# A change to a kernel

A Trainium2 kernel in Tile for eight cores. Each change is traced through the code before it is run; then its result is given, and at the end why.

## The inputs

From the reference program:

~~~python
D_MODEL = 1024
BATCH = 1
SEQ = 2048
DEPTH = 1
D_INNER = 2 * D_MODEL
M_WIDTH = D_INNER // 2
M_HEADS = 4
M_DV = M_WIDTH // M_HEADS
M_DQK = M_DV // 2
M_QK = M_HEADS * M_DQK
M_CHUNK = 128
GATE_CAP = 15.0
S_WIDTH = D_INNER - M_WIDTH
S_HEADDIM = 64
S_HEADS = S_WIDTH // S_HEADDIM
S_GROUPS = 2
S_STATE = 128
S_CONV = 4
S_CHUNK = 128
S_CONV_CH = S_WIDTH + 2 * S_GROUPS * S_STATE
EPS = 1e-6
IN_SIZES = (M_QK, M_QK, M_WIDTH, M_HEADS, M_HEADS, M_WIDTH, M_WIDTH, S_WIDTH, S_CONV_CH, S_HEADS)
D_IN_PROJ = sum(IN_SIZES)
SPLIT_POINTS = tuple(int(p) for p in np.cumsum(IN_SIZES)[:-1])
kernel_name = "hymba_mlstm_ssd_parallel_heads"
_first_inputs = setup_float32
~~~

The reference program's inputs, by name, type and shape, before any split over the cores:

~~~text
x: bfloat16 [1, 2048, 1024]
norm_w: bfloat16 [1, 1024]
w_in: bfloat16 [1, 1024, 6680]
b_igate: bfloat16 [1, 4]
b_fgate: bfloat16 [1, 4]
conv_w: bfloat16 [1, 1536, 4]
conv_b: bfloat16 [1, 1536]
dt_bias: bfloat16 [1, 16]
a_log: bfloat16 [1, 16]
d_skip: bfloat16 [1, 16]
mlstm_norm_w: bfloat16 [1, 1024]
ssd_norm_w: bfloat16 [1, 1024]
w_out: bfloat16 [1, 2048, 1024]
final_norm_w: bfloat16 [1024]
~~~

## The kernel

This version passes the check below.

~~~python
from contextlib import nullcontext
from concourse import bass, mybir
from concourse.libnrt import (
    PhysicalAddress,
    get_dma_mask_from_physical,
    logical_to_physical_core_id,
)
F32 = mybir.dt.float32
BF = mybir.dt.bfloat16
HF = mybir.dt.float16
ALU = mybir.AluOpType
AF = mybir.ActivationFunctionType
ET = mybir.EngineType
P = 128
D = 1024
EPS = 1e-6
T = 256
GROUPS = [list(range(8))]
def input_shard_spec():
    return {"x": (None, ("core_a", "core_b", "hbm"), None)}
def kernel(tc, ins, outs):
    nc = tc.nc
    out = outs[0]
    x, w_in, w_out = ins["x"], ins["w_in"], ins["w_out"]
    pid_v = nc.vector.partition_id()
    with (
        tc.sbuf_pool(name="cst", bufs=1) as cst,
        tc.sbuf_pool(name="wp", bufs=6) as wp,
        tc.sbuf_pool(name="big", bufs=1) as big,
        tc.sbuf_pool(name="tmp", bufs=2) as tmp,
        tc.psum_pool(name="pp", bufs=6) as pp,
        tc.psum_pool(name="ptr", bufs=1) as ptr,
        tc.psum_pool(name="psm", bufs=1) as psm,
    ):
        mid_pool = tc.sbuf_pool(name="mid", bufs=1)
        mid = mid_pool.__enter__()
        def bank():
            return pp.tile([P, 512], F32, name="pp")
        order0 = tc.manual_schedule(engines={ET.PE, ET.Activation, ET.SP, ET.DVE})
        order0.__enter__()
        nc.scalar.preload_act_table(AF.Exp)
        x_tok = big.tile([P, 2, D], BF, name="x_tok")
        for t in (1, 0):
            nc.sync.dma_start(out=x_tok[:, t, :], in_=x[0, t * P : (t + 1) * P, :])
        rows = cst.tile([8, P], BF, name="rows")
        cbr = cst.tile([12, P], BF, name="cbr")
        gb = cst.tile([P, 24], BF, name="gb")
        hb = cst.tile([P, 32], BF, name="hb")
        wg = cst.tile([P, 8, 24], BF, name="wg")
        cwr = cst.tile([12, P, 4], BF, name="cwr")
        fw = cst.tile([P, D], BF, name="fw")
        mwb = cst.tile([P, D], BF, name="mwb")
        swb = cst.tile([P, D], BF, name="swb")
        nc.scalar.dma_start(out=rows[0:8, :], in_=ins["norm_w"][0, :].rearrange("(k p) -> k p", p=P))
        def load_w(c0, parts=(slice(0, 8),), cols=(slice(0, 512),), after=None):
            w = wp.tile([P, 8, 512], BF, name="w")
            if after is not None:
                nc.vector.tensor_copy(w[:, 0, 0:1], after)
            for ks in parts:
                for cs in cols:
                    nc.sync.dma_start(
                        out=w[:, ks, cs],
                        in_=w_in[0, ks.start * P : ks.stop * P, c0 + cs.start : c0 + cs.stop].rearrange("(k p) n -> p k n", p=P),
                    )
            return w
        w_k = load_w(512, parts=(slice(0, 4), slice(4, 8)))
        nc.scalar.dma_start(out=wg[:, :, 0:8], in_=w_in[0, :, 2048:2056].rearrange("(k p) n -> p k n", p=P))
        nc.scalar.dma_start(out=wg[:, :, 8:24], in_=w_in[0, :, 6664:6680].rearrange("(k p) n -> p k n", p=P))
        for name, sl in (("b_igate", gb[:, 0:4]), ("b_fgate", gb[:, 4:8]), ("dt_bias", gb[:, 8:24])):
            nc.sync.dma_start(out=sl, in_=ins[name][0, :].partition_broadcast(P))
        w_v = [load_w(1024)]
        nc.sync.dma_start(out=hb[:, 0:16], in_=ins["a_log"][0, :].partition_broadcast(P))
        nc.sync.dma_start(out=cwr[:], in_=ins["conv_w"][0, :, :].rearrange("(k p) f -> k p f", p=P))
        nc.sync.dma_start(out=cbr[:], in_=ins["conv_b"][0, :].rearrange("(k p) -> k p", p=P))
        w_bc = load_w(6152)
        gm = big.tile([P, 2, D], BF, name="gm")
        warm = gm[:, 0, 0:512]
        nc.vector.memset(warm, 0.0)
        idf = cst.tile([P, P], F32, name="idf")
        nc.gpsimd.memset(idf[:], 0.0)
        nc.gpsimd.affine_select(out=idf[:], in_=idf[:], compare_op=ALU.not_equal, fill=1.0, base=0, pattern=[[-1, P]], channel_multiplier=1)
        idh = cst.tile([P, P], HF, name="idh")
        nc.gpsimd.tensor_copy(idh[:], idf[:])
        idb = cst.tile([P, P], BF, name="idb")
        nc.gpsimd.tensor_copy(idb[:], idf[:])
        ones = cst.tile([P, P], F32, name="ones")
        nc.vector.memset(ones[:], 1.0)
        onesb = cst.tile([P, 1], BF, name="onesb")
        nc.vector.memset(onesb[:], 1.0)
        mhalf = cst.tile([P, 4], F32, name="mhalf")
        nc.vector.memset(mhalf[:], -0.5)
        def rsqrt(o, i):
            nc.gpsimd.tensor_tensor(o, i, mhalf[:, 0 : o.shape[1]], ALU.pow)
        m8 = cst.tile([P, 8], F32, name="m8")
        nc.vector.memset(m8[:], 1.0)
        nc.vector.memset(m8[:, 0:1], 0.0)
        hmask = cst.tile([P, 1], F32, name="hmask")
        upper = cst.tile([P, P], F32, name="upper")
        nc.gpsimd.affine_select(out=upper[:], in_=ones[:], compare_op=ALU.is_ge, fill=0.0, base=0, pattern=[[1, P]], channel_multiplier=-1)
        def warm_up(n):
            p = bank()
            for _ in range(n):
                nc.tensor.matmul(p[:], lhsT=warm[:, 0:P], rhs=warm, start=True, stop=True)
        warm_up(10)
        xT = big.tile([P, 8, 264], HF, name="xT")
        xn = mid.tile([P, 2, D], HF, name="xn")
        ssx = cst.tile([P, 4], F32, name="ssx")
        rx = cst.tile([P, 4], F32, name="rx")
        nc.vector.memset(ssx[:], 1.0)
        ssb = cst.tile([P, 2], F32, name="ssb")
        for t in (1, 0):
            nc.scalar.activation(xn[:, t, 0:512], x_tok[:, t, 0:512], AF.Square, scale=1.0 / 32.0, accum_out=ssx[:, t : t + 1])
            nc.vector.scalar_tensor_tensor(xn[:, t, 512:D], x_tok[:, t, 512:D], 1.0 / 1024.0, x_tok[:, t, 512:D], ALU.mult, ALU.mult, accum_out=ssb[:, t : t + 1])
            nc.vector.tensor_scalar(rx[:, t : t + 1], ssx[:, t : t + 1], ssb[:, t : t + 1], EPS, ALU.add, ALU.add)
            rsqrt(rx[:, t : t + 1], rx[:, t : t + 1])
        for t in (1, 0):
            nc.vector.tensor_scalar(xn[:, t, :], x_tok[:, t, :], rx[:, t : t + 1], None, ALU.mult)
            if t == 1:
                prow = ptr.tile([P, 1024], BF, name="tr")
                nc.tensor.transpose(prow[:, 0:8], rows[0:8, :], idb[0:8, 0:8])
                nrm = cst.tile([P, 8], F32, name="nrm")
                nc.vector.tensor_copy(nrm[:], prow[:, 0:8])
        def halo_send():
            halo = mid.tile([P, 8, 3], HF, name="halo")
            nc.vector.tensor_copy(halo[:], xT[:, :, 256:259])
            with tc.collective(replica_groups=GROUPS, shared_outs=[halos[:]], sems=1) as cc:
                (rs,) = cc.sems
                inc = cc.remote_dma_broadcast_einops(halos[:], halo[:].rearrange("p k n -> p (k n)"), remote_sem=rs, repeat="R p f -> S p R f")
                cc.wait_inc(rs, inc, acquire=[halos[:]])
        halos = mid.tile([P, 8, 24], HF, name="halos")
        for t in (1, 0):
            tsl = slice(3 + t * P, 3 + (t + 1) * P)
            for k0, k1 in ((0, 5), (5, 8)):
                pt = bank()[:].bitcast(HF)
                for k in range(k0, k1):
                    nc.tensor.transpose(pt[:, (k - k0) * P : (k - k0 + 1) * P], xn[:, t, k * P : (k + 1) * P], idh[:])
                if k0 == 0:
                    nc.vector.tensor_tensor(
                        xT[:, 0:5, tsl],
                        pt[:, 0:640].rearrange("p (k n) -> p k n", k=5),
                        nrm[:, 0:5].unsqueeze(2).to_broadcast([P, 5, P]),
                        ALU.mult,
                    )
                else:
                    for k in range(5, 8):
                        nc.scalar.activation(xT[:, k, tsl], pt[:, (k - 5) * P : (k - 4) * P], AF.Copy, scale=nrm[:, k : k + 1])
            if t == 1:
                halo_send()
        def xt(k, t):
            return xT[:, k, 3 + t * P : 3 + (t + 1) * P]
        def proj_tok(w, t):
            p = bank()
            for k in range(8):
                nc.tensor.matmul(p[:], lhsT=xt(k, t), rhs=w[:, k, :], start=(k == 0), stop=(k == 7))
            return p
        xbcT = big.tile([P, 12, T], BF, name="xbcT")
        cb2 = cst.tile([P, 12], F32, name="cb2")
        cw2 = cst.tile([P, 4, 16], F32, name="cw2")
        def xbc_a(w, c0, c):
            p = bank()
            for k in range(8):
                nc.tensor.matmul(p[:, 0:259], lhsT=w[:, k, c0 : c0 + P], rhs=xT[:, k, 0:259], start=(k == 0), stop=(k == 7))
            acc = mid.tile([P, T], F32, name="acc", bufs=3)
            nc.scalar.activation(acc[:], p[:, 0:256], AF.Identity, bias=cb2[:, c : c + 1], scale=cw2[:, 0, c : c + 1])
            for f in range(1, 4):
                nc.vector.scalar_tensor_tensor(acc[:], p[:, f : f + 256], cw2[:, f, c : c + 1], acc[:], ALU.mult, ALU.add)
            return acc
        def xbc_b(acc, c):
            tc_ = mid.tile([P, T], F32, name="tc_", bufs=3)
            nc.scalar.activation(tc_[:], acc[:], AF.Tanh)
            nc.vector.scalar_tensor_tensor(xbcT[:, c, :], tc_[:], 1.0, acc[:], ALU.add, ALU.mult)
        def xbc_tile(w, c0, c):
            with tc.high_priority() if c >= 4 else nullcontext():
                xbc_b(xbc_a(w, c0, c), c)
        ktok = mid.tile([P, 2, 512], HF, name="ktok")
        kw = mid.tile([P, 2, 512], BF, name="kw")
        v = big.tile([P, 2, D], BF, name="v")
        qT = mid.tile([P, 4, T], HF, name="qT")
        def k_fin(t):
            nc.gpsimd.tensor_tensor(
                kw[:, t, :].rearrange("p (h n) -> p h n", h=4),
                ktok[:, t, :].rearrange("p (h n) -> p h n", h=4),
                kw_s[:, t, :].unsqueeze(2).to_broadcast([P, 4, P]),
                ALU.mult,
            )
        def v_unit(w, j, t):
            p = proj_tok(w, t)
            nc.scalar.copy(v[:, t, j * 512 : (j + 1) * 512], p[:])
        def q_unit(w, h):
            p = bank()
            for k in range(8):
                nc.tensor.matmul(p[:, 0:T], lhsT=w[:, k, h * P : (h + 1) * P], rhs=xT[:, k, 3:259], start=(k == 0), stop=(k == 7))
            nc.scalar.activation(qT[:, h, :], p[:, 0:T], AF.Copy, scale=float(P) ** -0.5)
        gz = big.tile([P, 2, D], BF, name="gz")
        def z_unit(w, j, t):
            p = proj_tok(w, t)
            tz = tmp.tile([P, 512], BF, name="tz")
            nc.scalar.activation(tz[:], p[:], AF.Tanh, scale=0.5)
            nc.vector.scalar_tensor_tensor(gm[:, t, j * 512 : j * 512 + 512], tz[:], 1.0, p[:], ALU.add, ALU.mult)
        def o_unit(w, j, t):
            js = slice(j * 512, (j + 1) * 512)
            p = proj_tok(w, t)
            to = tmp.tile([P, 512], BF, name="tz")
            nc.scalar.activation(to[:], p[:], AF.Tanh, scale=0.5)
            nc.vector.scalar_tensor_tensor(to[:], to[:], 1.0, mwb[:, js], ALU.add, ALU.mult)
            nc.vector.tensor_tensor(gm[:, t, js], to[:], gm[:, t, js], ALU.mult)
        def zs_unit(w, j, t):
            p = proj_tok(w, t)
            tz = tmp.tile([P, 512], BF, name="tz")
            nc.scalar.activation(tz[:], p[:], AF.Tanh, scale=0.5)
            nc.vector.scalar_tensor_tensor(gz[:, t, j * 512 : j * 512 + 512], tz[:], 1.0, p[:], ALU.add, ALU.mult)
        pg = psm.tile([P, 512], F32, name="sm")
        def gate_mm(t):
            for k in range(8):
                nc.tensor.matmul(pg[:, t * 24 : t * 24 + 24], lhsT=xt(k, t), rhs=wg[:, k, :], start=(k == 0), stop=(k == 7))
        p_k = [bank(), bank()]
        for hf in range(2):
            for t in (1, 0):
                for k in range(hf * 4, hf * 4 + 4):
                    nc.tensor.matmul(p_k[t][:], lhsT=xt(k, t), rhs=w_k[:, k, :], start=(k == 0), stop=(k == 7))
            if hf == 0:
                gate_mm(0)
                gate_mm(1)
        g0 = cst.tile([P, 2, 24], F32, name="g0")
        nc.vector.tensor_tensor(g0[:], pg[:, 0:48].rearrange("p (t c) -> p t c", t=2), gb[:].unsqueeze(1).to_broadcast([P, 2, 24]), ALU.add)
        th = cst.tile([P, 2, 8], F32, name="th")
        nc.scalar.activation(th[:], g0[:, :, 0:8], AF.Tanh, scale=1.0 / 15.0)
        e20 = cst.tile([P, 2, 20], F32, name="e20")
        nc.vector.tensor_scalar(e20[:, :, 0:4], th[:, :, 4:8], -15.0, None, ALU.mult)
        nc.vector.scalar_tensor_tensor(e20[:, :, 4:20], g0[:, :, 8:24], -1.0, g0[:, :, 8:24], ALU.mult, ALU.min)
        eA = cst.tile([P, 16], F32, name="eA")
        nc.scalar.activation(eA[:], hb[:, 0:16], AF.Exp)
        nc.scalar.activation(e20[:], e20[:], AF.Exp)
        l20 = cst.tile([P, 2, 20], F32, name="l20")
        nc.scalar.activation(l20[:], e20[:], AF.Ln, bias=1.0)
        dt = cst.tile([P, 2, 16], F32, name="dt")
        nc.vector.scalar_tensor_tensor(dt[:], g0[:, :, 8:24], 0.0, l20[:, :, 4:20], ALU.max, ALU.add)
        lndt = cst.tile([P, 2, 16], F32, name="lndt")
        nc.vector.tensor_scalar(lndt[:], dt[:], 1e-18, None, ALU.max)
        nc.scalar.activation(lndt[:], lndt[:], AF.Ln)
        tin = cst.tile([P, 2, 20], F32, name="tin")
        nc.vector.tensor_scalar(tin[:, :, 0:4], l20[:, :, 0:4], -1.0, None, ALU.mult)
        nc.vector.scalar_tensor_tensor(tin[:, :, 4:20], dt[:], -1.0, eA[:].unsqueeze(1).to_broadcast([P, 2, 16]), ALU.mult, ALU.mult)
        w_v.append(load_w(1536, after=tin[:, 0, 0:1]))
        nc.sync.dma_start(out=hb[:, 16:32], in_=ins["d_skip"][0, :].partition_broadcast(P))
        w_xs = [load_w(5128), None]
        for t in range(2):
            nc.scalar.copy(ktok[:, t, :], p_k[t][:])
        v_unit(w_v[0], 0, 0)
        pc = psm.tile([P, 512], F32, name="sm")
        tin2 = tin[:].rearrange("p t c -> p (t c)")
        nc.tensor.matmul(pc[:, 0:40], lhsT=upper[:], rhs=tin2, start=True, stop=True)
        nc.tensor.matmul(pc[:, 40:80], lhsT=ones[:], rhs=tin2, start=True, stop=True)
        cum = cst.tile([P, 4, 20], F32, name="cum")
        nc.vector.tensor_copy(cum[:], pc[:, 0:80].rearrange("p (a c) -> p a c", a=4))
        nc.vector.tensor_tensor(cum[:, 1:4:2, :], cum[:, 1:4:2, :], cum[:, 2, :].unsqueeze(1).to_broadcast([P, 2, 20]), ALU.add)
        u2 = cst.tile([P, 2, 4], F32, name="u2")
        u = u2[:]
        nc.vector.scalar_tensor_tensor(u, th[:, :, 0:4], 15.0, cum[:, 0:2, 0:4], ALU.mult, ALU.subtract)
        prow = ptr.tile([P, 1024], BF, name="tr")
        nc.tensor.transpose(prow[:, 0:12], cbr[:], idb[0:12, 0:12])
        for f in range(4):
            nc.tensor.transpose(prow[:, 64 + 16 * f : 76 + 16 * f], cwr[:, :, f], idb[0:12, 0:12])
        nc.vector.tensor_scalar(cb2[:], prow[:, 0:12], 0.5, None, ALU.mult)
        nc.vector.tensor_scalar(cw2[:, :, 0:12], prow[:, 64:128].rearrange("p (f c) -> p f c", f=4)[:, :, 0:12], 0.5, None, ALU.mult)
        nc.vector.tensor_copy(hmask[:], m8[:, bass.ds(pid_v, 1)])
        nc.vector.tensor_scalar(
            xT[:, :, 0:3],
            halos[:, bass.ds((pid_v + 7) % 8, 1), :].rearrange("p o (k n) -> p (o k) n", k=8),
            hmask[:],
            None,
            ALU.mult,
        )
        v_unit(w_v[0], 0, 1)
        prw = psm.tile([P, 512], F32, name="sm")
        for t in range(2):
            nc.tensor.transpose(prw[0:4, t * P : (t + 1) * P], u[:, t, :], idf[:])
        for t in range(2):
            nc.tensor.transpose(prw[0:16, T + t * P : T + (t + 1) * P], cum[:, t, 4:20], idf[:])
        R = cst.tile([4, T], F32, name="R")
        nc.vector.tensor_copy(R[:], prw[0:4, 0:T])
        Mr = cst.tile([4, T], F32, name="Mr")
        nc.vector.tensor_tensor_scan(Mr[:], R[:], R[:], -1e30, ALU.max, ALU.max)
        arow_s = cst.tile([16, 2, P], F32, name="arow_s")
        nc.vector.tensor_copy(arow_s[:].rearrange("p t n -> p (t n)"), prw[0:16, T : 2 * T])
        arow_d = tc.dram_tile([2, 16, P], F32, name="arow_d")
        nc.sync.dma_start(out=arow_d.rearrange("t h n -> h t n"), in_=arow_s[:])
        nc.sync.dma_start(out=mwb[:], in_=ins["mlstm_norm_w"][0, :].partition_broadcast(P))
        w_z = [load_w(3080), None]
        arow = mid.tile([P, 2, 16, P], F32, name="arow")
        for t in range(2):
            nc.sync.dma_start(out=arow[:, t].rearrange("p h n -> p (h n)"), in_=arow_d[t].rearrange("h n -> (h n)").partition_broadcast(P))
            if t == 0:
                w_xs[1] = load_w(5640)
                w_o = [load_w(2056), None]
        w_q = load_w(0)
        w_z[1] = load_w(3592)
        Mr_d = tc.dram_tile([4, T], F32, name="Mr_d")
        nc.gpsimd.dma_start(out=Mr_d, in_=Mr[:])
        Mb = mid.tile([P, 4, T], F32, name="Mb")
        nc.sync.dma_start(out=Mb[:].rearrange("p h n -> p (h n)"), in_=Mr_d.rearrange("h n -> (h n)").partition_broadcast(P))
        w_o[1] = load_w(2568)
        nc.sync.dma_start(out=swb[:], in_=ins["ssd_norm_w"][0, :].partition_broadcast(P))
        w_zs = [load_w(4104), load_w(4616)]
        um = cst.tile([4, P], F32, name="um")
        nc.vector.tensor_copy(um[:], Mr[:, T - 1 : T].to_broadcast([4, P]))
        a8 = xbc_a(w_bc, 0, 8)
        a9 = xbc_a(w_bc, P, 9)
        pm = psm.tile([P, 512], F32, name="sm")
        nc.tensor.matmul(pm[:, 0:4], lhsT=um[:], rhs=idf[0:4, 0:4], start=True, stop=True)
        for t in range(2):
            nc.tensor.transpose(pm[:, 4 + 4 * t : 8 + 4 * t], Mr[:, t * P : (t + 1) * P], idf[0:4, 0:4])
        um_r = cst.tile([P, 12], F32, name="um_r")
        nc.vector.tensor_copy(um_r[:], pm[:, 0:12])
        mine = cst.tile([P, 24], F32, name="mine")
        nc.vector.tensor_copy(mine[:, 0:4], cum[:, 3, 0:4])
        nc.vector.tensor_tensor(mine[:, 4:8], cum[:, 3, 0:4], um_r[:, 0:4], ALU.add)
        nc.vector.tensor_copy(mine[:, 8:24], cum[:, 3, 4:20])
        every = cst.tile([P, 8, 24], F32, name="every")
        with tc.collective(replica_groups=GROUPS, shared_outs=[every[:]], sems=1) as cc:
            (rs,) = cc.sems
            inc = cc.remote_dma_broadcast_einops(every[:], mine[:], remote_sem=rs, repeat="R p f -> S p R f")
            cc.wait_inc(rs, inc, acquire=[every[:]])
        ar = cst.tile([P, 6, 16], F32, name="ar")
        nc.gpsimd.tensor_tensor(ar[:, 0, :], cum[:, 2, 4:20], cum[:, 0, 4:20], ALU.subtract)
        nc.gpsimd.tensor_tensor(ar[:, 1, :], cum[:, 3, 4:20], cum[:, 1, 4:20], ALU.subtract)
        nc.gpsimd.tensor_tensor(ar[:, 2, :], cum[:, 3, 4:20], cum[:, 0, 4:20], ALU.subtract)
        nc.gpsimd.tensor_copy(ar[:, 3, :], cum[:, 0, 4:20])
        nc.gpsimd.tensor_tensor(ar[:, 4, :], cum[:, 1, 4:20], cum[:, 2, 4:20], ALU.subtract)
        nc.gpsimd.tensor_copy(ar[:, 5, :], cum[:, 2, 4:20])
        nc.gpsimd.tensor_tensor(ar[:, 0:2, :], ar[:, 0:2, :], lndt[:], ALU.add)
        nc.gpsimd.tensor_tensor(ar[:, 2, :], ar[:, 2, :], lndt[:, 0, :], ALU.add)
        kw_s = cst.tile([P, 2, 4], F32, name="kw_s")
        nc.vector.tensor_tensor(kw_s[:], u, um_r[:, 0:4].unsqueeze(1).to_broadcast([P, 2, 4]), ALU.subtract)
        nc.scalar.activation(kw_s[:], kw_s[:], AF.Exp)
        nc.scalar.activation(ar[:], ar[:], AF.Exp)
        xbc_b(a8, 8)
        v_unit(w_v[1], 1, 0)
        xbc_b(a9, 9)
        a10 = xbc_a(w_bc, 2 * P, 10)
        v_unit(w_v[1], 1, 1)
        xbc_b(a10, 10)
        a11 = xbc_a(w_bc, 3 * P, 11)
        for t in range(2):
            k_fin(t)
        xbc_b(a11, 11)
        order0.__exit__(None, None, None)
        xbc_tile(w_xs[0], 0 * P, 0)
        Btok = big.tile([P, 2, 256], BF, name="Btok")
        pt = ptr.tile([P, 1024], BF, name="tr")
        for t in range(2):
            for g in range(2):
                nc.tensor.transpose(pt[:, (t * 2 + g) * P : (t * 2 + g + 1) * P], xbcT[:, 8 + g, t * P : (t + 1) * P], idb[:])
        nc.scalar.copy(Btok[:].rearrange("p t n -> p (t n)"), pt[:, 0:512])
        xbc_tile(w_xs[0], 1 * P, 1)
        kT = mid.tile([P, 4, T], HF, name="kT")
        pt = ptr.tile([P, 1024], HF, name="tr")
        for h in range(4):
            for t in range(2):
                nc.tensor.transpose(pt[:, h * T + t * P : h * T + (t + 1) * P], ktok[:, t, h * P : (h + 1) * P], idh[:])
        nc.scalar.copy(kT[:].rearrange("p h n -> p (h n)"), pt[:])
        z_unit(w_z[0], 0, 0)
        bs = cst.tile([P, 2, 16], F32, name="bs")
        nc.gpsimd.tensor_tensor(bs[:], lndt[:], cum[:, 0:2, 4:20], ALU.subtract)
        idD = big.tile([P, 16, P], BF, name="idD")
        nc.gpsimd.tensor_tensor(idD[:], idb[:].unsqueeze(1).to_broadcast([P, 16, P]), hb[:, 16:32].unsqueeze(2).to_broadcast([P, 16, P]), ALU.mult)
        Es = big.tile([P, 2, 16, P], BF, name="Es")
        for t in range(2):
            nc.gpsimd.tensor_tensor(arow[:, t], arow[:, t], bs[:, t, :].unsqueeze(2).to_broadcast([P, 16, P]), ALU.add)
            nc.gpsimd.affine_select(out=arow[:, t], in_=arow[:, t], compare_op=ALU.is_ge, fill=-1e30, base=0, pattern=[[0, 16], [1, P]], channel_multiplier=-1)
        xbc_tile(w_xs[0], 2 * P, 2)
        xbc_tile(w_xs[0], 3 * P, 3)
        z_unit(w_z[0], 0, 1)
        def es_exp(t):
            for hh in range(2):
                tc.keep_in_program_order(nc.scalar.activation(Es[:, t, hh * 8 : hh * 8 + 8, :], arow[:, t, hh * 8 : hh * 8 + 8, :], AF.Exp))
        mm = cst.tile([P, 4, 9], F32, name="mm")
        nc.vector.memset(mm[:], 0.0)
        for h in range(4):
            nc.vector.tensor_tensor_scan(mm[:, h, 1:9], every[:, :, h], every[:, :, 4 + h], 0.0, ALU.add, ALU.max)
        mprev = cst.tile([P, 4], F32, name="mprev")
        nc.vector.tensor_copy(mprev[:], mm[:, :, bass.ds(pid_v, 1)].rearrange("p h o -> p (h o)"))
        dec = cst.tile([P, 8, 6, 4], F32, name="dec")
        mnext = mm[:, :, 1:9].rearrange("p h i -> p i h")
        nc.vector.tensor_tensor(dec[:, :, 0, :], every[:, :, 0:4], mm[:, :, 0:8].rearrange("p h i -> p i h"), ALU.add)
        nc.vector.tensor_tensor(dec[:, :, 0, :], dec[:, :, 0, :], mnext, ALU.subtract)
        nc.vector.tensor_copy(dec[:, :, 1:5, :].rearrange("p i a b -> p i (a b)"), every[:, :, 8:24])
        nc.vector.tensor_tensor(dec[:, :, 5, :], every[:, :, 4:8], mnext, ALU.subtract)
        nc.scalar.activation(dec[:], dec[:], AF.Exp)
        sl4 = cst.tile([P, 4], F32, name="sl4")
        nc.vector.tensor_copy(sl4[:], dec[:, bass.ds(pid_v, 1), 5, :].rearrange("p o h -> p (o h)"))
        fac = cst.tile([P, 3, 8], F32, name="fac")
        nc.vector.memset(fac[:], 0.0)
        nc.vector.tensor_copy(fac[:, 0, 1:7].unsqueeze(2), dec[:, 1:7, 0, :][:, :, bass.ds(pid_v // 2, 1)])
        nc.vector.tensor_copy(fac[:, 1:3, 1:7].rearrange("p j i -> p i j"), dec[:, 1:7, 1:5, :].rearrange("p i a b -> p i (a b)")[:, :, bass.ds(pid_v * 2, 2)])
        Mt = cst.tile([P, 2, 4], F32, name="Mt")
        nc.vector.tensor_tensor(Mt[:], um_r[:, 4:12].rearrange("p (t h) -> p t h", t=2), mprev[:].unsqueeze(1).to_broadcast([P, 2, 4]), ALU.max)
        mt = cst.tile([P, 2, 4], F32, name="mt")
        nc.vector.tensor_tensor(mt[:], Mt[:], cum[:, 0:2, 0:4], ALU.add)
        nc.vector.tensor_scalar(mt[:], mt[:], -1.0, 34.5, ALU.mult, ALU.min)
        nc.scalar.activation(mt[:], mt[:], AF.Exp)
        nc.vector.scalar_tensor_tensor(mt[:], mt[:], 16.0 * EPS, mt[:], ALU.mult, ALU.mult)
        xbc_tile(w_xs[1], 0 * P, 4)
        es_exp(0)
        CBs = big.tile([P, 2, 384], BF, name="CBs")
        for g in range(2):
            p = bank()
            nc.tensor.matmul(p[:, 0:256], lhsT=xbcT[:, 8 + g, 0:P], rhs=xbcT[:, 10 + g, :], start=True, stop=True)
            nc.tensor.matmul(p[:, 256:384], lhsT=xbcT[:, 8 + g, P:T], rhs=xbcT[:, 10 + g, P:T], start=True, stop=True)
            nc.scalar.copy(CBs[:, g, :], p[:, 0:384])
        def es_cb(t, g, eng):
            e = Es[:, t, g * 8 : g * 8 + 8, :]
            eng.tensor_tensor(e, e, CBs[:, g, 256 * t : 256 * t + P].unsqueeze(1).to_broadcast([P, 8, P]), ALU.mult)
            eng.tensor_tensor(e, e, idD[:, g * 8 : g * 8 + 8, :], ALU.add)
        for g in range(2):
            es_cb(0, g, nc.gpsimd)
        xbc_tile(w_xs[1], 1 * P, 5)
        o_unit(w_o[0], 0, 0)
        send1 = mid.tile([P, 8, 258], BF, name="send1")
        nc.vector.memset(send1[:, :, 128:130], 0.0)
        for hp in range(2):
            p = bank()
            for hh in range(2):
                h = hp * 2 + hh
                for t in range(2):
                    nc.tensor.matmul(p[:, hh * 256 : hh * 256 + 256], lhsT=kw[:, t, h * P : (h + 1) * P], rhs=v[:, t, h * 256 : h * 256 + 256], start=(t == 0), stop=(t == 1))
            for hh in range(2):
                h = hp * 2 + hh
                nc.scalar.activation(send1[:, 2 * h : 2 * h + 2, 0:P], p[:, hh * 256 : hh * 256 + 256].rearrange("p (s n) -> p s n", s=2), AF.Copy, scale=sl4[:, h : h + 1])
        pn = psm.tile([P, 512], F32, name="sm")
        for h in range(4):
            for t in range(2):
                nc.tensor.matmul(pn[:, h : h + 1], lhsT=kw[:, t, h * P : (h + 1) * P], rhs=onesb[:], start=(t == 0), stop=(t == 1))
        for j in range(2):
            nc.vector.tensor_tensor(send1[:].rearrange("p (h j) n -> p h j n", j=2)[:, :, j, 128:129], pn[:, 0:4].unsqueeze(2), sl4[:].unsqueeze(2), ALU.mult)
        xbc_tile(w_xs[1], 2 * P, 6)
        xbc_tile(w_xs[1], 3 * P, 7)
        o_unit(w_o[0], 0, 1)
        q_unit(w_q, 0)
        q_unit(w_q, 1)
        xs = big.tile([P, 2, D], BF, name="xs")
        xw = big.tile([P, 3, D], BF, name="xw")
        def h16(ap):
            return ap.rearrange("p (h n) -> p h n", h=16)
        order1 = tc.manual_schedule(engines={ET.PE})
        order1.__enter__()
        z_unit(w_z[1], 1, 0)
        for t in range(2):
            pt = ptr.tile([P, 1024], BF, name="tr") if t == 0 else bank()[:].bitcast(BF)
            for c in range(8):
                nc.tensor.transpose(pt[:, c * P : (c + 1) * P], xbcT[:, c, t * P : (t + 1) * P], idb[:])
            nc.vector.tensor_tensor(h16(xw[:, 2 - t, :]), h16(pt[:, 0:D]), ar[:, 2 - t, :].unsqueeze(2).to_broadcast([P, 16, 64]), ALU.mult)
            nc.scalar.copy(xs[:, t, :], pt[:, 0:D])
        q_unit(w_q, 2)
        q_unit(w_q, 3)
        for g in range(2):
            p = bank()
            nc.tensor.matmul(p[:], lhsT=Btok[:, 0, g * P : (g + 1) * P], rhs=xw[:, 2, g * 512 : g * 512 + 512], start=True, stop=False)
            nc.tensor.matmul(p[:], lhsT=Btok[:, 1, g * P : (g + 1) * P], rhs=xw[:, 1, g * 512 : g * 512 + 512], start=False, stop=True)
            nc.scalar.copy(send1[:, g * 4 : g * 4 + 4, 130:258], p[:].rearrange("p (s n) -> p s n", s=4))
        es_exp(1)
        order1.__exit__(None, None, None)
        recv1 = mid.tile([P, 8, 258], BF, name="recv1")
        with tc.collective(replica_groups=GROUPS, shared_outs=[recv1[:]], sems=1) as cc:
            (rs,) = cc.sems
            inc = cc.remote_dma_broadcast_einops(recv1[:], send1[:], remote_sem=rs, rearrange="R p S f -> S p R f")
            cc.wait_inc(rs, inc, acquire=[recv1[:]])
        order = tc.manual_schedule(engines={ET.Activation, ET.DVE})
        order.__enter__()
        Pm = big.tile([P, 3, 4, P], BF, name="Pm")
        qs = big.tile([P, 4, T], BF, name="qs")
        Eq = mid.tile([P, 4, T], BF, name="Eq")
        def score(b):
            si, ji = ((0, 0), (0, 1), (1, 1))[b]
            Em = mid.tile([P, 512], BF, name="Em", bufs=2)
            for h in range(4):
                M = Mk[:, ji, h, :] if si == ji else Mb[:, h, ji * P : (ji + 1) * P]
                nc.scalar.activation(Em[:, h * P : (h + 1) * P], M, AF.Exp, bias=u2[:, si, h : h + 1], scale=-1.0)
            p = bank()
            for h in range(4):
                nc.tensor.matmul(p[:, h * P : (h + 1) * P], lhsT=kT[:, h, si * P : (si + 1) * P], rhs=qT[:, h, ji * P : (ji + 1) * P], start=True, stop=True)
            nc.vector.tensor_tensor(Pm[:, b].rearrange("p h n -> p (h n)"), p[:], Em[:], ALU.mult)
        def qscale(t):
            ts_ = slice(t * P, (t + 1) * P)
            for h in range(4):
                nc.scalar.activation(Eq[:, h, ts_], Mb[:, h, ts_], AF.Exp, bias=mprev[:, h : h + 1], scale=-1.0)
            nc.vector.tensor_tensor(qs[:, :, ts_], qT[:, :, ts_], Eq[:, :, ts_], ALU.mult)
        send2 = mid.tile([P, 8, 258], BF, name="send2")
        preM = mid.tile([P, 6, 130], F32, name="preM")
        preS = mid.tile([P, 6, 2, 64], F32, name="preS")
        nc.gpsimd.memset(send2[:, 0, :], 0.0)
        def r1s(i):
            return recv1[:, i, 130:258].rearrange("p (j n) -> p j n", j=2)
        nc.vector.tensor_tensor(Mb[:], Mb[:], mprev[:].unsqueeze(2).to_broadcast([P, 4, T]), ALU.max)
        Mk = mid.tile([P, 2, 4, P], F32, name="Mk")
        for t in range(2):
            nc.gpsimd.affine_select(out=Mk[:, t], in_=Mb[:, :, t * P : (t + 1) * P], compare_op=ALU.is_ge, fill=1e30, base=0, pattern=[[0, 4], [1, P]], channel_multiplier=-1)
        nc.gpsimd.tensor_copy(send2[:, 1, :], recv1[:, 0, :])
        for i in range(1, 7):
            mp = recv1[:, 0, 0:130] if i == 1 else preM[:, i - 2, :]
            sp = r1s(0) if i == 1 else preS[:, i - 2]
            nc.vector.scalar_tensor_tensor(preM[:, i - 1, :], mp, fac[:, 0, i : i + 1], recv1[:, i, 0:130], ALU.mult, ALU.add)
            nc.vector.scalar_tensor_tensor(preS[:, i - 1, 1], sp[:, 1], fac[:, 2, i : i + 1], r1s(i)[:, 1], ALU.mult, ALU.add)
            nc.gpsimd.tensor_tensor(preS[:, i - 1, 0], sp[:, 0], fac[:, 1, i : i + 1].to_broadcast([P, 64]), ALU.mult)
            nc.gpsimd.tensor_tensor(preS[:, i - 1, 0], preS[:, i - 1, 0], r1s(i)[:, 0], ALU.add)
        nc.gpsimd.tensor_copy(send2[:, 2:8, 130:258], preS[:].rearrange("p i j n -> p i (j n)"))
        es_cb(1, 0, nc.gpsimd)
        o_unit(w_o[1], 1, 0)
        score(0)
        nc.scalar.copy(send2[:, 2:8, 0:130], preM[:])
        recv2 = big.tile([P, 8, 258], BF, name="recv2")
        with tc.collective(replica_groups=GROUPS, shared_outs=[recv2[:]], sems=1) as cc:
            (rs,) = cc.sems
            inc = cc.remote_dma_broadcast_einops(recv2[:], send2[:], remote_sem=rs, rearrange="R p S f -> S p R f")
            cc.wait_inc(rs, inc, acquire=[recv2[:]])
        z_unit(w_z[1], 1, 1)
        score(1)
        qscale(0)
        o_unit(w_o[1], 1, 1)
        score(2)
        qscale(1)
        es_cb(1, 1, nc.vector)
        wo = []
        for k in range(0, 16, 4):
            w = wp.tile([P, 8, 512], BF, name="w")
            nc.gpsimd.tensor_copy(w[:, 0, 0:1], recv1[:, 0, 0:1] if k < 8 else recv2[:, 0, 0:1])
            w4 = w[:].rearrange("p (k a) n -> p k (a n)", a=2)
            nc.sync.dma_start(out=w4, in_=w_out[0, k * P : (k + 4) * P, :].rearrange("(k p) n -> p k n", p=P))
            wo += [w4[:, i, :] for i in range(4)]
        nc.sync.dma_start(out=fw[:], in_=ins["final_norm_w"][:].partition_broadcast(P))
        for j in range(2):
            zs_unit(w_zs[j], j, 0)
        nc.gpsimd.tensor_tensor(h16(xw[:, 0, :]), h16(xs[:, 0, :]), ar[:, 0, :].unsqueeze(2).to_broadcast([P, 16, 64]), ALU.mult)
        order.__exit__(None, None, None)
        hmid = big.tile([P, 8, 2, 64], BF, name="hmid")
        nc.gpsimd.tensor_tensor(
            hmid[:],
            recv2[:, :, 130:258].rearrange("p s (j n) -> p s j n", j=2),
            ar[:, 5, :].rearrange("p (s j) -> p s j", j=2).unsqueeze(3).to_broadcast([P, 8, 2, 64]),
            ALU.mult,
        )
        mid_pool.__exit__(None, None, None)
        late_pool = tc.sbuf_pool(name="late", bufs=1)
        late = late_pool.__enter__()
        fin = late.tile([P, 2, D], BF, name="fin")
        allr = late.tile([P, 2, 7, D], BF, name="allr")
        mixT = late.tile([P, 2, 16, P], BF, name="mixT")
        st = cst.tile([P, 2, 32], F32, name="st")
        with tc.collective(replica_groups=GROUPS, shared_outs=[allr[:]], sems=4) as cc:
            order2 = tc.manual_schedule(engines={ET.PE, ET.Activation, ET.DVE, ET.Pool})
            order2.__enter__()
            B = [bank() for _ in range(6)]
            mixes = [late.tile([P, 2 * D], BF, name=f"mix{t}") for t in range(2)]
            def bm_pe(t, nums):
                ts_ = slice(t * P, (t + 1) * P)
                den = psm.tile([P, 512], F32, name="sm")
                for h in range(4):
                    hv = slice(h * 256, h * 256 + 256)
                    o = nums[h // 2][:, (h % 2) * 256 : (h % 2) * 256 + 256]
                    dn = den[:, h : h + 1]
                    steps = [(Pm[:, t, h, :], v[:, 0, hv], onesb[:])]
                    if t == 1:
                        steps.append((Pm[:, 2, h, :], v[:, 1, hv], onesb[:]))
                    steps.append((qs[:, h, ts_], recv2[:, 2 * h : 2 * h + 2, 0:P], recv2[:, 2 * h, 128:129]))
                    for n_, (l_, r_, d_) in enumerate(steps):
                        nc.tensor.matmul(o, lhsT=l_, rhs=r_, start=(n_ == 0), stop=(n_ == len(steps) - 1))
                    for n_, (l_, r_, d_) in enumerate(steps):
                        nc.tensor.matmul(dn, lhsT=l_, rhs=d_, start=(n_ == 0), stop=(n_ == len(steps) - 1))
                return den
            def bm_norm(t, nums, den):
                s = st[:, t, :]
                for h in range(4):
                    junk = tmp.tile([P, 512], BF, name="junk")
                    nc.scalar.activation(junk[:, 0:256], nums[h // 2][:, (h % 2) * 256 : (h % 2) * 256 + 256], AF.Square, scale=0.25, accum_out=s[:, h : h + 1])
                nc.scalar.activation(s[:, 4:8], den[:, 0:4], AF.Square, scale=4e-3)
            def bm_rs(t):
                s = st[:, t, :]
                nc.vector.tensor_tensor(s[:, 4:8], s[:, 4:8], mt[:, t, :], ALU.max)
                nc.vector.tensor_tensor(s[:, 4:8], s[:, 4:8], s[:, 0:4], ALU.add)
                rsqrt(s[:, 4:8], s[:, 4:8])
            def bm_mix(t, nums):
                s = st[:, t, :]
                mix = mixes[t]
                for h in range(4):
                    nc.scalar.activation(mix[:, h * 256 : h * 256 + 256], nums[h // 2][:, (h % 2) * 256 : (h % 2) * 256 + 256], AF.Copy, scale=s[:, 4 + h : 5 + h])
                    if h % 2 == 1:
                        hv = slice((h - 1) * 256, (h + 1) * 256)
                        nc.vector.tensor_tensor(mix[:, hv], mix[:, hv], gm[:, t, hv], ALU.mult)
            def bs_po(t, g, po):
                gs = slice(g * 512, g * 512 + 512)
                if t == 0:
                    nc.tensor.matmul(po[:], lhsT=xbcT[:, 10 + g, 0:P], rhs=recv2[:, 4 * g : 4 * g + 4, 130:258], start=True, stop=True)
                else:
                    nc.tensor.matmul(po[:], lhsT=CBs[:, g, P:T], rhs=xw[:, 0, gs], start=True, stop=False)
                    nc.tensor.matmul(po[:], lhsT=xbcT[:, 10 + g, P:T], rhs=hmid[:, 4 * g : 4 * g + 4, :, :].rearrange("p s j n -> p (s j n)"), start=False, stop=True)
            def bs_pd(t, g, pd):
                for hh in range(8):
                    h = g * 8 + hh
                    nc.tensor.matmul(pd[:, hh * 64 : hh * 64 + 64], lhsT=Es[:, t, h, :], rhs=xs[:, t, h * 64 : h * 64 + 64], start=True, stop=True)
            def bs_y0(t, g, po):
                y = late.tile([P, 512], F32, name="y", bufs=2)
                nc.vector.tensor_tensor(
                    y[:].rearrange("p (h n) -> p h n", h=8),
                    po[:].rearrange("p (h n) -> p h n", h=8),
                    ar[:, 3 + t, g * 8 : g * 8 + 8].unsqueeze(2).to_broadcast([P, 8, 64]),
                    ALU.mult,
                )
                return y
            def bs_y1(t, g, y, pd):
                nc.vector.tensor_tensor(y[:], y[:], pd[:], ALU.add)
                nc.vector.scalar_tensor_tensor(y[:], y[:], 0.5, gz[:, t, g * 512 : g * 512 + 512], ALU.mult, ALU.mult)
            def bs_norm(t, g, y):
                s = st[:, t, :]
                junk = tmp.tile([P, 512], BF, name="junk")
                nc.scalar.activation(junk[:, 0:512], y[:], AF.Square, accum_out=s[:, 8 + g : 9 + g])
                nc.gpsimd.tensor_scalar(s[:, 10 + g : 11 + g], s[:, 8 + g : 9 + g], 1.0 / 512.0, EPS, ALU.mult, ALU.add)
                rsqrt(s[:, 10 + g : 11 + g], s[:, 10 + g : 11 + g])
            def bs_mix(t, g, y):
                gs = slice(g * 512, g * 512 + 512)
                nc.vector.scalar_tensor_tensor(mixes[t][:, D + g * 512 : D + g * 512 + 512], y[:], st[:, t, 10 + g : 11 + g], swb[:, gs], ALU.mult, ALU.mult)
            def zs_pe(w, t, p):
                for k in range(8):
                    nc.tensor.matmul(p[:], lhsT=xt(k, t), rhs=w[:, k, :], start=(k == 0), stop=(k == 7))
            def zs_act(p):
                tz = tmp.tile([P, 512], BF, name="tz")
                nc.scalar.activation(tz[:], p[:], AF.Tanh, scale=0.5)
                return tz
            def zs_fin(j, t, p, tz):
                nc.vector.scalar_tensor_tensor(gz[:, t, j * 512 : j * 512 + 512], tz[:], 1.0, p[:], ALU.add, ALU.mult)
            def mix_t(t, half, b):
                for qf in (2 * half, 2 * half + 1):
                    pt = ptr.tile([P, 1024], BF, name="tr") if b[qf % 2] is None else b[qf % 2][:].bitcast(BF)
                    for k in range(4 * qf, 4 * qf + 4):
                        nc.tensor.transpose(pt[:, (k % 4) * P : (k % 4 + 1) * P], mixes[t][:, k * P : (k + 1) * P], idb[:])
                    dst = mixT[:, t, qf * 4 : qf * 4 + 4, :].rearrange("p k n -> p (k n)")
                    if qf % 2 == 0:
                        nc.scalar.copy(dst, pt[:, 0:512])
                    else:
                        nc.vector.tensor_copy(dst, pt[:, 0:512])
            def proj(t, half, nh, pos, start):
                for k in range(8 * half, 8 * half + 8):
                    nc.tensor.matmul(pos[nh][:], lhsT=mixT[:, t, k, :], rhs=wo[k][:, nh * 512 : nh * 512 + 512], start=(start and k % 8 == 0), stop=(half == 1 and k == 15))
            def final_ss(t, i, src):
                junk = tmp.tile([P, 512], BF, name="junk")
                nc.scalar.activation(junk[:, 0 : src.shape[1]], src, AF.Square, scale=1.0 / 32.0, accum_out=st[:, t, 16 + i : 17 + i])
            def final_rs(t, last):
                s = st[:, t, :]
                nc.scalar.activation(s[:, 20:21], s[:, 16 + last : 17 + last], AF.Sqrt, bias=s[:, 19:20])
                nc.vector.reciprocal(s[:, 20:21], s[:, 20:21])
            ztr = ptr.tile([P, 1024], BF, name="tr")[:].bitcast(F32)
            zs_pe(w_zs[0], 1, ztr)
            tz = zs_act(ztr)
            zs_fin(0, 1, ztr, tz)
            den = bm_pe(0, B[4:6])
            bs_po(0, 0, B[0])
            bs_po(0, 1, B[2])
            ya = bs_y0(0, 0, B[0])
            bm_norm(0, B[4:6], den)
            bm_rs(0)
            yb = bs_y0(0, 1, B[2])
            bs_pd(0, 0, B[1])
            bs_pd(0, 1, B[3])
            bs_y1(0, 0, ya, B[1])
            zs_pe(w_zs[1], 1, B[0])
            bm_mix(0, B[4:6])
            den = bm_pe(1, B[1:3])
            tz = zs_act(B[0])
            bs_norm(0, 0, ya)
            bs_y1(0, 1, yb, B[3])
            mix_t(0, 0, (None, B[3]))
            bm_norm(1, B[1:3], den)
            bs_norm(0, 1, yb)
            zs_fin(1, 1, B[0], tz)
            bs_mix(0, 0, ya)
            bs_mix(0, 1, yb)
            pos = [B[4], B[5]]
            proj(0, 0, 0, pos, True)
            bm_rs(1)
            mix_t(0, 1, (None, B[0]))
            bs_po(1, 0, B[3])
            bs_pd(1, 0, B[0])
            ya = bs_y0(1, 0, B[3])
            bs_y1(1, 0, ya, B[0])
            bm_mix(1, B[1:3])
            nc.scalar.preload_act_table(AF.Sqrt)
            bs_norm(1, 0, ya)
            proj(0, 0, 1, pos, True)
            bs_po(1, 1, B[1])
            bs_pd(1, 1, B[0])
            yb = bs_y0(1, 1, B[1])
            bs_y1(1, 1, yb, B[0])
            bs_norm(1, 1, yb)
            bs_mix(1, 0, ya)
            proj(0, 1, 0, pos, False)
            mix_t(1, 0, (None, B[2]))
            res = [late.tile([P, 512], F32, name=f"res{i}") for i in range(2)]
            nc.vector.tensor_tensor(res[0][:], pos[0][:], x_tok[:, 0, 0:512], ALU.add)
            final_ss(0, 0, res[0][:])
            nc.gpsimd.tensor_scalar(st[:, 0, 19:20], st[:, 0, 16:17], EPS, None, ALU.add)
            proj(0, 1, 1, pos, False)
            bs_mix(1, 1, yb)
            nc.vector.tensor_tensor(res[1][:], pos[1][:], x_tok[:, 0, 512:D], ALU.add)
            final_ss(0, 1, res[1][:])
            final_rs(0, 1)
            parts = ((B[3][:], slice(0, 512)), (B[1][:, 0:256], slice(512, 768)), (B[4][:, 0:256], slice(768, D)))
            def proj1(half, ps):
                for k in range(8 * half, 8 * half + 8):
                    for p_, cs in ps:
                        nc.tensor.matmul(p_, lhsT=mixT[:, 1, k, :], rhs=wo[k][:, cs], start=(k == 0 and cs.start == 0), stop=(k == 15))
            proj1(0, parts[0:1])
            for i in range(2):
                ns = slice(i * 512, i * 512 + 512)
                nc.vector.scalar_tensor_tensor(fin[:, 0, ns], res[i][:], st[:, 0, 20:21], fw[:, ns], ALU.mult, ALU.mult)
            mix_t(1, 1, (None, B[2]))
            for p_, cs in parts[1:3]:
                nc.tensor.matmul(p_, lhsT=idb[:], rhs=x_tok[:, 1, cs], start=True, stop=False)
            proj1(0, parts[1:3])
            s1 = st[:, 1, :]
            pre = [late.tile([P, 512], F32, name="y", bufs=2) for i in range(2)]
            proj1(1, parts[0:1])
            nc.vector.tensor_tensor(res[0][:], parts[0][0], x_tok[:, 1, 0:512], ALU.add)
            final_ss(1, 0, res[0][:])
            nc.vector.tensor_tensor(pre[0][:], res[0][:], fw[:, 0:512], ALU.mult)
            p_, cs = parts[1]
            proj1(1, parts[1:2])
            final_ss(1, 1, p_)
            nc.vector.tensor_tensor(pre[1][:, 0:256], p_, fw[:, cs], ALU.mult)
            nc.vector.scalar_tensor_tensor(s1[:, 19:20], s1[:, 16:17], EPS, s1[:, 17:18], ALU.add, ALU.add)
            p_, cs = parts[2]
            proj1(1, parts[2:3])
            final_ss(1, 2, p_)
            final_rs(1, 2)
            nc.vector.tensor_scalar(fin[:, 1, 0:512], pre[0][:], s1[:, 20:21], None, ALU.mult)
            nc.scalar.activation(fin[:, 1, 512:768], pre[1][:, 0:256], AF.Copy, scale=s1[:, 20:21])
            nc.vector.scalar_tensor_tensor(fin[:, 1, cs], p_, s1[:, 20:21], fw[:, cs], ALU.mult, ALU.mult)
            order2.__exit__(None, None, None)
            def deliver(t):
                pieces = [(slice(0, 512), 2 * t), (slice(512, D), 2 * t + 1)]
                for arm in tc.SwitchCoreId([ET.Pool, ET.SP]):
                    rank = arm.logical % 8
                    base = arm.logical - rank
                    me = arm.pa.phys
                    if rank == 0:
                        if t == 0:
                            cc.wait_entry_barrier(synchronizes=[allr[:]])
                        nc.sync.dma_start(out=out[0, t * P : (t + 1) * P, :], in_=fin[:, t, :])
                        n_inc = 0
                        for r in range(1, 8):
                            src = logical_to_physical_core_id(base + r, arm.node_id_4)
                            n_inc += bin(get_dma_mask_from_physical(src, me)).count("1")
                        for ns, sem in pieces:
                            cc.wait_inc(cc.sems[sem], n_inc, acquire=[allr[:, t, :, ns]])
                            nc.sync.dma_start(
                                out=out[0, :, :].rearrange("(r u p) n -> p u r n", r=8, u=2)[:, t, 1:8, ns],
                                in_=allr[:, t, :, ns],
                            )
                    else:
                        dst = logical_to_physical_core_id(base, arm.node_id_4)
                        pa_ = PhysicalAddress.from_phys(dst, node_id=arm.node_id_4)
                        for ns, sem in pieces:
                            cc.remote_dma(
                                allr[:, t, rank - 1, ns],
                                fin[:, t, ns],
                                remote_sem=cc.sems[sem],
                                pid=pa_.pnc,
                                routing_id=pa_.rid,
                                dma_engine_mask=get_dma_mask_from_physical(me, dst),
                            )
            deliver(0)
            deliver(1)
        late_pool.__exit__(None, None, None)
~~~

## The check

Each version is built for the chip and then run in the instruction-level simulator with its race detector on. The run must end, and the outputs must be finite and agree with the reference within bounds. A version can fail by a data race, a semaphore race, a deadlock, NaN or inf, wrong values, a read of memory that it has not written, or a refusal by the build. The simulator fills memory that was never written with NaN and refuses most reads of bytes that still belong to an earlier tile. Tile gives a tile its slot at its first write; tiles of one tag take their slots in the order in which the code first writes them, while other ready work may be reordered; a deadlock over slots is found when the kernel is built.

## Change 1, to the kernel above

~~~diff
--- before.py
+++ after.py
@@ -371,9 +371,8 @@
         xbc_tile(w_xs[0], 2 * P, 2)
         xbc_tile(w_xs[0], 3 * P, 3)
         z_unit(w_z[0], 0, 1)
-        def es_exp(t):
-            for hh in range(2):
-                tc.keep_in_program_order(nc.scalar.activation(Es[:, t, hh * 8 : hh * 8 + 8, :], arow[:, t, hh * 8 : hh * 8 + 8, :], AF.Exp))
+        def es_exp(t, hh):
+            tc.keep_in_program_order(nc.scalar.activation(Es[:, t, hh * 8 : hh * 8 + 8, :], arow[:, t, hh * 8 : hh * 8 + 8, :], AF.Exp))
         mm = cst.tile([P, 4, 9], F32, name="mm")
         nc.vector.memset(mm[:], 0.0)
         for h in range(4):
@@ -401,7 +400,8 @@
         nc.scalar.activation(mt[:], mt[:], AF.Exp)
         nc.vector.scalar_tensor_tensor(mt[:], mt[:], 16.0 * EPS, mt[:], ALU.mult, ALU.mult)
         xbc_tile(w_xs[1], 0 * P, 4)
-        es_exp(0)
+        es_exp(0, 0)
+        es_exp(0, 1)
         CBs = big.tile([P, 2, 384], BF, name="CBs")
         for g in range(2):
             p = bank()
@@ -409,13 +409,14 @@
             nc.tensor.matmul(p[:, 256:384], lhsT=xbcT[:, 8 + g, P:T], rhs=xbcT[:, 10 + g, P:T], start=True, stop=True)
             nc.scalar.copy(CBs[:, g, :], p[:, 0:384])
         def es_cb(t, g, eng):
+            es_c(t, g, eng)
+            es_d(t, g, eng)
+        def es_d(t, g, eng):
+            e = Es[:, t, g * 8 : g * 8 + 8, :]
+            eng.tensor_tensor(e, e, idD[:, g * 8 : g * 8 + 8, :], ALU.add)
+        def es_c(t, g, eng):
             e = Es[:, t, g * 8 : g * 8 + 8, :]
             eng.tensor_tensor(e, e, CBs[:, g, 256 * t : 256 * t + P].unsqueeze(1).to_broadcast([P, 8, P]), ALU.mult)
-            eng.tensor_tensor(e, e, idD[:, g * 8 : g * 8 + 8, :], ALU.add)
-        for g in range(2):
-            es_cb(0, g, nc.gpsimd)
-        xbc_tile(w_xs[1], 1 * P, 5)
-        o_unit(w_o[0], 0, 0)
         send1 = mid.tile([P, 8, 258], BF, name="send1")
         nc.vector.memset(send1[:, :, 128:130], 0.0)
         for hp in range(2):
@@ -451,6 +452,14 @@
                 nc.tensor.transpose(pt[:, c * P : (c + 1) * P], xbcT[:, c, t * P : (t + 1) * P], idb[:])
             nc.vector.tensor_tensor(h16(xw[:, 2 - t, :]), h16(pt[:, 0:D]), ar[:, 2 - t, :].unsqueeze(2).to_broadcast([P, 16, 64]), ALU.mult)
             nc.scalar.copy(xs[:, t, :], pt[:, 0:D])
+            if t == 0:
+                es_exp(1, 0)
+                es_c(1, 0, nc.gpsimd)
+                nc.vector.tensor_tensor(Mb[:], Mb[:], mprev[:].unsqueeze(2).to_broadcast([P, 4, T]), ALU.max)
+                Mk = mid.tile([P, 2, 4, P], F32, name="Mk")
+                for t in range(2):
+                    nc.gpsimd.affine_select(out=Mk[:, t], in_=Mb[:, :, t * P : (t + 1) * P], compare_op=ALU.is_ge, fill=1e30, base=0, pattern=[[0, 4], [1, P]], channel_multiplier=-1)
+                es_d(1, 0, nc.gpsimd)
         q_unit(w_q, 2)
         q_unit(w_q, 3)
         for g in range(2):
@@ -458,7 +467,7 @@
             nc.tensor.matmul(p[:], lhsT=Btok[:, 0, g * P : (g + 1) * P], rhs=xw[:, 2, g * 512 : g * 512 + 512], start=True, stop=False)
             nc.tensor.matmul(p[:], lhsT=Btok[:, 1, g * P : (g + 1) * P], rhs=xw[:, 1, g * 512 : g * 512 + 512], start=False, stop=True)
             nc.scalar.copy(send1[:, g * 4 : g * 4 + 4, 130:258], p[:].rearrange("p (s n) -> p s n", s=4))
-        es_exp(1)
+        es_exp(1, 1)
         order1.__exit__(None, None, None)
         recv1 = mid.tile([P, 8, 258], BF, name="recv1")
         with tc.collective(replica_groups=GROUPS, shared_outs=[recv1[:]], sems=1) as cc:
@@ -491,10 +500,6 @@
         nc.gpsimd.memset(send2[:, 0, :], 0.0)
         def r1s(i):
             return recv1[:, i, 130:258].rearrange("p (j n) -> p j n", j=2)
-        nc.vector.tensor_tensor(Mb[:], Mb[:], mprev[:].unsqueeze(2).to_broadcast([P, 4, T]), ALU.max)
-        Mk = mid.tile([P, 2, 4, P], F32, name="Mk")
-        for t in range(2):
-            nc.gpsimd.affine_select(out=Mk[:, t], in_=Mb[:, :, t * P : (t + 1) * P], compare_op=ALU.is_ge, fill=1e30, base=0, pattern=[[0, 4], [1, P]], channel_multiplier=-1)
         nc.gpsimd.tensor_copy(send2[:, 1, :], recv1[:, 0, :])
         for i in range(1, 7):
             mp = recv1[:, 0, 0:130] if i == 1 else preM[:, i - 2, :]
@@ -504,7 +509,6 @@
             nc.gpsimd.tensor_tensor(preS[:, i - 1, 0], sp[:, 0], fac[:, 1, i : i + 1].to_broadcast([P, 64]), ALU.mult)
             nc.gpsimd.tensor_tensor(preS[:, i - 1, 0], preS[:, i - 1, 0], r1s(i)[:, 0], ALU.add)
         nc.gpsimd.tensor_copy(send2[:, 2:8, 130:258], preS[:].rearrange("p i j n -> p i (j n)"))
-        es_cb(1, 0, nc.gpsimd)
         o_unit(w_o[1], 1, 0)
         score(0)
         nc.scalar.copy(send2[:, 2:8, 0:130], preM[:])
@@ -519,7 +523,6 @@
         o_unit(w_o[1], 1, 1)
         score(2)
         qscale(1)
-        es_cb(1, 1, nc.vector)
         wo = []
         for k in range(0, 16, 4):
             w = wp.tile([P, 8, 512], BF, name="w")
@@ -530,7 +533,6 @@
         nc.sync.dma_start(out=fw[:], in_=ins["final_norm_w"][:].partition_broadcast(P))
         for j in range(2):
             zs_unit(w_zs[j], j, 0)
-        nc.gpsimd.tensor_tensor(h16(xw[:, 0, :]), h16(xs[:, 0, :]), ar[:, 0, :].unsqueeze(2).to_broadcast([P, 16, 64]), ALU.mult)
         order.__exit__(None, None, None)
         hmid = big.tile([P, 8, 2, 64], BF, name="hmid")
         nc.gpsimd.tensor_tensor(
@@ -539,6 +541,7 @@
             ar[:, 5, :].rearrange("p (s j) -> p s j", j=2).unsqueeze(3).to_broadcast([P, 8, 2, 64]),
             ALU.mult,
         )
+        tc.keep_in_program_order(nc.gpsimd.tensor_tensor(h16(xw[:, 0, :]), h16(xs[:, 0, :]), ar[:, 0, :].unsqueeze(2).to_broadcast([P, 16, 64]), ALU.mult))
         mid_pool.__exit__(None, None, None)
         late_pool = tc.sbuf_pool(name="late", bufs=1)
         late = late_pool.__enter__()
@@ -650,7 +653,6 @@
             ztr = ptr.tile([P, 1024], BF, name="tr")[:].bitcast(F32)
             zs_pe(w_zs[0], 1, ztr)
             tz = zs_act(ztr)
-            zs_fin(0, 1, ztr, tz)
             den = bm_pe(0, B[4:6])
             bs_po(0, 0, B[0])
             bs_po(0, 1, B[2])
@@ -658,21 +660,24 @@
             bm_norm(0, B[4:6], den)
             bm_rs(0)
             yb = bs_y0(0, 1, B[2])
+            zs_fin(0, 1, ztr, tz)
             bs_pd(0, 0, B[1])
             bs_pd(0, 1, B[3])
             bs_y1(0, 0, ya, B[1])
             zs_pe(w_zs[1], 1, B[0])
+            bs_y1(0, 1, yb, B[3])
+            es_c(1, 1, nc.vector)
             bm_mix(0, B[4:6])
+            es_d(1, 1, nc.vector)
             den = bm_pe(1, B[1:3])
+            bs_norm(0, 0, ya)
+            bs_norm(0, 1, yb)
             tz = zs_act(B[0])
-            bs_norm(0, 0, ya)
-            bs_y1(0, 1, yb, B[3])
             mix_t(0, 0, (None, B[3]))
             bm_norm(1, B[1:3], den)
-            bs_norm(0, 1, yb)
-            zs_fin(1, 1, B[0], tz)
             bs_mix(0, 0, ya)
             bs_mix(0, 1, yb)
+            zs_fin(1, 1, B[0], tz)
             pos = [B[4], B[5]]
             proj(0, 0, 0, pos, True)
             bm_rs(1)
~~~

### Trace

1. The hunks, in the diff's order.
 - `es_exp(t)` becomes `es_exp(t, hh)`, covering half of `Es[:, t]` (8 heads).
 - `es_exp(0)` becomes two calls, `(0, 0)` and `(0, 1)`.
 - `es_cb` is split into `es_c` (multiply by `CBs`) and `es_d` (add `idD`). Under it the diff removes the loop `es_cb(0, g, nc.gpsimd)`, the line `xbc_tile(w_xs[1], 1 * P, 5)` and the line `o_unit(w_o[0], 0, 0)`.
 - Inside the transpose loop, at `t == 0`: `es_exp(1, 0)`, `es_c(1, 0)`, the maximum into `Mb`, the tile `Mk` with two `affine_select`s, `es_d(1, 0)`.
 - `es_exp(1)` becomes `es_exp(1, 1)`.
 - The old `Mb`/`Mk` lines, `es_cb(1, 0, nc.gpsimd)` and `es_cb(1, 1, nc.vector)` go.
 - The write of `xw[:, 0, :]` moves behind `hmid`, with `keep_in_program_order`.
 - In `order2`: `zs_fin(0, 1)` moves after `yb`; `bs_y1(0, 1)` moves earlier; `es_c(1, 1)` and `es_d(1, 1)` are put around `bm_mix(0)`; both `bs_norm(0, ·)` come before `zs_act(B[0])`; `zs_fin(1, 1)` follows the `bs_mix` calls.

2. `es_exp` halves. For `hh = 0` heads 0..7 are written, for `hh = 1` heads 8..15. The calls are (0,0), (0,1), (1,0), (1,1), so all of `Es[:, 0:2]` still gets its exponentials. `arow[:, t]` has its bias and mask applied on Pool earlier in the code. This closes.

3. `es_c` and `es_d` as names. `es_cb` refers to both when called, and both are defined before the first new call, so Python finds them. In the new text the calls are `es_c(1, 0)`, `es_d(1, 0)`, `es_c(1, 1)`, `es_d(1, 1)`. Is there any call with `t = 0`? The loop that made it was removed and no `+` line has `es_cb(0`, `es_c(0` or `es_d(0`. Thus `Es[:, 0]` stays the bare exponential, with neither the `CBs` factor nor the `idD` term, and `bs_pd(0, g, ·)` uses it as `lhsT`. That is finite but wrong for the first token tile.

4. Could the removed lines be restored in a part of the file between hunks? The line offsets answer it. After hunk 1 the shift is -1, after hunk 2 it is 0, after hunk 3 (13 lines to 14) it is +1, and hunk 4 starts at -451 +452, also +1. No inserted lines lie in between. The context `xbc_tile(w_xs[1], 2 * P, 6)` and `(…, 3 * P, 7)` stays; channel tile 5 does not return.

5. Who writes `xbcT[:, 5, :]`? The only writer is `xbc_b`: `nc.vector.scalar_tensor_tensor(xbcT[:, c, :], …)`. The values of c that are called: 8, 9, 10, 11 under `order0`; 0, 1, 2, 3 from `w_xs[0]`; then 4, 6, 7 from `w_xs[1]`. c = 5 has no writer now.

6. Who reads it? The loop `for c in range(8): nc.tensor.transpose(pt[:, c * P : (c + 1) * P], xbcT[:, c, t * P : (t + 1) * P], idb[:])`. Trip t = 0, c = 0 reads `xbcT[:, 0, 0:128]`, written. Trip c = 5 reads `xbcT[:, 5, 0:128]`, unwritten, into `pt[:, 640:768]`. Trip t = 1, c = 5 reads columns 128..255 of the same row.

7. What do those bytes hold? `xbcT` is a tile of `big`, a pool with `bufs=1` open for the whole kernel; its name is used once, so no earlier tile held that slot in the code. The check fills unwritten memory with NaN. Those NaNs go on: `xw[:, 2 - t, 640:768]` and `xs[:, t, 640:768]` take them, heads 10 and 11. `xw[:, 1:3]` enters the `Btok` matmul for g = 1, so `send1[:, 4:8, 130:258]` holds NaN, which is sent to the other cores. `xs` is also the moving operand of `bs_pd(0, 1, ·)`, and `bs_norm`'s `accum_out` then spreads NaN over group 1, and `proj` over the row. No line clears it.

8. `o_unit(w_o[0], 0, 0)` is not restored either. `gm[:, 0, 0:512]` keeps the value from `z_unit`, without the tanh gate or `mwb`. A finite wrong factor, but later than the NaN.

9. The new block in the loop. The inner `for t in range(2)` leaves t = 1, but the outer range sets t itself, and the lines after it use literals. `Mb` now takes its maximum before the collective; `mprev` is written above and `Mb` was loaded by a DMA, and Tile tracks both. The readers of `Mb` and `Mk` (`score`, `qscale`) come later. `Mk` remains the same Python name at function level. This closes.

10. `order2`. Could the moves make a cycle? `zs_fin(0, 1)` reads `ztr` on DVE after `bs_y0(0, 1)`, which needs only `bs_po(0, 1, B[2])`; the next `tr` tile is in `mix_t(0, 0)`, later on PE. `zs_fin(1, 1)` must precede PE's reuse of `B[0]` in `mix_t(0, 1)`; on DVE it waits behind `bs_mix(0, ·)`, which waits for the two `bs_norm` calls, which need `bs_y1(0, ·)` from `B[1]` and `B[3]`. PE's `bs_pd` writes those before. `bm_pe(1, B[1:3])` waits for the readers of `B[1]` and `B[2]`, both earlier on DVE. No loop of waits appears.

11. `es_c(1, 1)` and `es_d(1, 1)` on DVE: operands `Es`, `CBs` and `idD` all lie in `big`, SBUF bf16, legal there, and `bs_pd(1, 1, ·)` comes later in program order. `xw[:, 0, :]` is written on Pool before `bs_po(1, ·)` reads it. SBUF does not grow.

12. Weighing. Three pieces of work vanish: `Es[:, 0]` without its factors, the missing output gate and the unwritten `xbcT[:, 5, :]`. The last is met on every schedule and earliest in data flow, in the transpose loop; its content in the simulator is NaN, which reaches the exchange and the outputs. The forecast is a failure by NaN, with the never-written read as its cause and so the nearest other label; wrong values would only be seen if the NaN were absent.

Verdict before the run: it produces NaN or inf (chance of passing: 2 in 100).

### Result

The version produced NaN or inf.

~~~text
concourse.bass_interp.WorkerFailure: Worker process crashed during simulation: 1 (exit code 1), 2 (exit code 1), 3 (exit code 1), 4 (exit code 1), 5 (exit code 1), 6 (exit code 1), 7 (exit code 1), 8 (exit code 1)
Worker 1 raised bass_rust.NonfiniteError: tr_799 has 16384 nan elements, 12.5%
(The other workers' errors are in this exception's `raised`, and on stderr.)
~~~

## Trying a fix

Steps 5 to 7 found it: `tr_799` is the first `tr` tile of the transpose loop, and its 16384 NaN elements, 12.5% of 128 by 1024, are the block c = 5. All three deletions named in steps 3, 5 and 8 must return, at their old place.

~~~diff
--- before.py
+++ after.py
@@ -418,4 +418,8 @@
             e = Es[:, t, g * 8 : g * 8 + 8, :]
             eng.tensor_tensor(e, e, CBs[:, g, 256 * t : 256 * t + P].unsqueeze(1).to_broadcast([P, 8, P]), ALU.mult)
+        for g in range(2):
+            es_cb(0, g, nc.gpsimd)
+        xbc_tile(w_xs[1], 1 * P, 5)
+        o_unit(w_o[0], 0, 0)
         send1 = mid.tile([P, 8, 258], BF, name="send1")
         nc.vector.memset(send1[:, :, 128:130], 0.0)
~~~

Channel tile 5 is written before its transposes, `Es[:, 0]` regains its factor and its diagonal term, and `gm[:, 0, 0:512]` its gate. The restored lines stand where the passing version had them and add no tile tag. The remaining risk is a fault that the NaN hid, chiefly a bank over-reuse in the reordered `order2`; tracing its queues finds none, so a pass is likely. Chance of passing: 91 in 100.

The patched version passed the check.

The pass confirms that with the three pieces back the NaN is gone and the reordered `order2` runs. It does not show what each piece does alone, and the patched version was not run on a chip. The patch cures the fault and gives up none of the moves. "must return, at their old place" is too strong for the place: `es_cb(0, g, nc.gpsimd)` could stand elsewhere between the `CBs` copies and `bs_pd(0, g, ·)`.

## Why change 1 failed

The rule is the check's: memory that was never written holds NaN. Each `xbc_b` writes one row of `xbcT`, and the transpose loop reads rows 0 to 7 whether or not each was written. Before the change `xbc_tile(w_xs[1], 1 * P, 5)` protected that read.

On a chip the version would do harm too, by the code: row 5 would be whatever SBUF held, and `Es[:, 0]` and `gm[:, 0, 0:512]` would lack factors, so the outputs would be wrong without any error (not run).

The trace in hindsight. Steps 5 and 6 decided it: no writer for c = 5, and a read of that row in the transpose loop.

Step 7 is false in "`send1[:, 4:8, 130:258]` holds NaN": the NaN columns of `xw` are 640 to 767, columns 128 to 255 of group 1, so only `send1[:, 5, 130:258]` would take them. Steps 7 and 12 also carry the NaN into the exchange and the outputs; the run stopped at the transposed tile from which `xw` and `xs` are filled, so it did not get that far.

The doubt in step 12 between NaN and a refused read is settled: the run reported NaN. The other losses, in steps 3 and 8, never showed in a run of their own; the patched version has all three removed pieces again. Step 10's finding of no cycle fits that version passing with the same `order2` lines.

To carry over. Where a change removes or moves calls that each write one part of a tile, list the parts that are still written against the parts that are read; here c = 5 of `range(8)` had lost its only writer.
